# A change to a kernel

A Trainium2 kernel in Tile. Each change is traced through the code before it is run; then its result is given, and at the end why.

## The inputs

From the reference program:

~~~python
D_MODEL = 1024
BATCH = 1
SEQ = 256
DEPTH = 2
N_A_LAYERS = DEPTH // 2
N_B_LAYERS = DEPTH - N_A_LAYERS
LRU_WIDTH = 1280
LRU_BLOCK = 256
LRU_HEADS = LRU_WIDTH // LRU_BLOCK
CONV_WIDTH = 4
LRU_C = 8.0
N_HEADS = 8
N_KV_HEADS = 4
HEAD_DIM = 128
KV_GROUP = N_HEADS // N_KV_HEADS
MOBA_BLOCK = 256
MOBA_TOPK = 3
Q_CHUNK = 16
REL_BUCKETS = 32
REL_MAX_DIST = 128
D_FF = -(-8 * D_MODEL // (3 * 256)) * 256
RMS_EPS = 1e-6
NEG_INF = -1e30
PLE_DIM = 256
D_MIX = D_MODEL
MLA_HEADS = 8
MLA_NOPE = 64
MLA_ROPE = 32
MLA_V = 64
Q_LORA = 256
KV_LORA = 128
DIL_HEADS = 8
DIL_HEAD_DIM = 64
DIL_CONFIGS = ((128, 1), (512, 4), (2048, 16))
D_FF_2 = 2816
MACARON = 0.5
ROPE_THETA = 10000.0
EPS = 1e-6
Q_BLOCK = 128
NEG = -1e30
N_NORMS = 8
MLA_WIDTH = MLA_HEADS * MLA_V
DIL_WIDTH = DIL_HEADS * DIL_HEAD_DIM
N_IN = Q_LORA + KV_LORA + MLA_ROPE + 3 * DIL_WIDTH
_drawn_inputs = setup_inputs
def setup_inputs(seed=0):
    out = dict(first_inputs(seed))
    for name, value in second_inputs(seed + 1).items():
        if name != "x":
            out[name + "_2"] = value
    return out
def setup_inputs(seed=0):
    import zlib
    import numpy as np
    out = dict(_drawn_inputs(seed))
    spreads = {}
    factors = {'norm_mix': 8.0,
     'norm_ffn': 6.23,
     'lru_b_gates': 8.0,
     'kv_mod_b': 3.214,
     'kv_norm': 8.0,
     'rel_bias': 3.537,
     'q_norm_2': 8.0,
     'kv_norm_2': 4.403,
     'group_out_norm_2': 3.312}
    for name, (base, spread) in spreads.items():
        noise = np.random.default_rng([zlib.crc32(name.encode()), seed]).standard_normal(out[name].shape)
        drawn = base * np.exp(spread * noise) if base else spread * noise
        out[name] = __import__('jax').numpy.asarray(drawn.astype(out[name].dtype))
    for name, factor in factors.items():
        out[name] = (out[name] * factor).astype(out[name].dtype)
    return out
~~~

## The kernel

This version passes the check below. Parts that the changes do not touch are left out, as marked.

~~~python
import math
from bisect import insort
from contextlib import ExitStack
import numpy as np
import concourse.bass as bass
import concourse.bacc as bacc
import concourse.tile as tile
from concourse import mybir
from concourse.bass_utils import run_bass_kernel_spmd
FT = mybir.dt.float32
FR = mybir.dt.float32r
I32 = mybir.dt.int32
AF = mybir.ActivationFunctionType
OP = mybir.AluOpType
AX = mybir.AxisListType
P = 128
T = 256
D = 1024
KD = 8
# ... lines 20 to 23 left out
CH = 16
EPS = 1e-6
MASKED = -1e30
GRP = 6
def rows(a, k, cols):
    return a[k * P:(k + 1) * P, cols]
def span(n):
    return slice(n * P, (n + 1) * P)
class Phase:
    def __init__(self, kind, order, src, nk):
        self.kind, self.order, self.src, self.nk = kind, order, src, nk
        self.base = None
def dense(nu, nk, src, first=GRP):
# ... lines 37 to 41 left out
    return dense(nu, nk, src, first=0)
def moving(nk, src, units=1, width=4):
    return Phase("V", [(n * width + u, k) for n in range(units) for k in range(nk) for u in range(width)], src, nk)
# ... lines 45 to 65 left out
def gate_up(g, u, i):
    def src(a, n, k):
        j, c = divmod(n, 8)
        m = j * 4 + c % (4 if j < 5 else 2)
        return rows(a[u if c >= (4 if j < 5 else 2) else g][i], k, span(m))
    return moving(KD, src, 11)
def plan():
    ph = {}
    ph["lx"] = Phase("T", [(u, k) for k in range(4) for u in range(KL)]
                     + [(u, k) for v in range(0, KL, 2) for k in range(4, KD) for u in (v, v + 1)],
                     lambda a, u, k: rows(a["lru_w_in"][0], k, span(KL + u)), KD)
    ph["lg"] = Phase("T", [(h * 4 + u, k) for h in range(5) for u in range(4) for k in range(2)],
                     lambda a, n, k: rows(a["lru_w_gates"][0, n // 4], k, span(n % 4)), 2)
# ... lines 79 to 90 stand in the diff
        ph[f"b{l}gu0"] = gate_up("ffn_gate_2", "ffn_up_2", (l, 0))
        ph[f"b{l}dn0"] = moving(KF, lambda a, u, k, l=l: rows(a["ffn_down_2"][l, 0], k, span(u)), 1, 8)
        ph[f"b{l}vd"] = moving(KD, lambda a, u, k, l=l: rows(a["w_in_2"][l], k, slice(C2 + 1024 + u * P, C2 + 1152 + u * P)))
        ph[f"b{l}za"] = dense(6, KD, lambda a, u, k, l=l: rows(a["w_in_2"][l], k, z_cols(u)))
        ph[f"b{l}zb"] = inner(6, KD, lambda a, u, k, l=l: rows(a["w_in_2"][l], k, z_cols(6 + u)))
        ph[f"b{l}kn"] = inner(4, 1, lambda a, u, k, l=l: rows(a["w_kv_up_2"][l], k, kn_cols(u)))
        ph[f"b{l}vm"] = moving(1, lambda a, u, k, l=l: rows(a["w_kv_up_2"][l], k, v_cols(u)))
        ph[f"b{l}q"] = inner(8, 2, lambda a, u, k, l=l: rows(a["w_q_up_2"][l], k, q_cols(u)))
        ph[f"b{l}o"] = moving(8, lambda a, u, k, l=l: rows(a["w_out_2"][l], (k + 4) % 8, span(u)), 1, 8)
        ph[f"b{l}gu1"] = gate_up("ffn_gate_2", "ffn_up_2", (l, 1))
# ... lines 101 to 111 left out
def stream(a):
    out = np.zeros((NCH, P, CH, P), np.float32)
    for p in PLAN.values():
        for j, (u, k) in enumerate(p.order):
            c, b = divmod(p.base + j, CH)
            out[c, :, b, :] = p.src(a, u, k)
    return out.reshape(NCH, P, CH * P)
MODS = [("m", 0, 1), ("m", 0, 0), ("m", 0, 2), ("m", 0, 4), ("m", 0, 3), ("m", 0, 5),
        ("kv", 0, 0), ("kv", 0, 1),
        ("m", 1, 1), ("m", 1, 0), ("m", 1, 2), ("m", 1, 4), ("m", 1, 3), ("m", 1, 5)]
# ... lines 122 to 130 stand in the diff
def mod_stream(a):
    out = []
    for v, i in MOD_PART:
        kind, l, j = MODS[v]
# ... lines 135 to 142 stand in the diff
    return np.ascontiguousarray(np.concatenate(out))
def vec_list(a):
    return [("nm", a["norm_mix"]), ("nf", a["norm_ffn"]), ("kn", a["kv_norm"]), ("fn", a["final_norm"]),
            ("cw", a["lru_conv_w"]), ("cb", a["lru_conv_b"]), ("bg", a["lru_b_gates"]), ("lam", a["lru_lambda"]),
            ("c", a["c"]), ("mb", a["mod_b"]), ("kmb", a["kv_mod_b"]), ("ng", a["norm_gains_2"]),
            ("qn", a["q_norm_2"]), ("kvn", a["kv_norm_2"]), ("go", a["group_out_norm_2"])]
VEC_SIZES = [("nm", 16), ("nf", 16), ("kn", 8), ("fn", 8), ("cw", 40), ("cb", 10), ("bg", 20), ("lam", 10),
             ("c", 8), ("mb", 96), ("kmb", 16), ("ng", 128), ("qn", 4), ("kvn", 2), ("go", 16), ("cst", 16)]
# ... lines 151 to 198 left out
        self.real = None
        self.users = 0
        self.free_at = 0.0
class View:
    def __init__(self, mem, base, dims, off, part, dtype, chain):
        self.mem, self.base, self.dims, self.off = mem, base, dims, off
        self.part, self.dtype, self.chain = part, dtype, chain
# ... lines 206 to 210 left out
        part, off, dims = self.part, self.off, []
# ... lines 212 to 228 left out
    def bitcast(self, dt):
        return View(self.mem, self.base, self.dims, self.off, self.part, dt, self.chain + [("bitcast", dt)])
    def split(self, n):
        (size, st), = self.dims
        return View(self.mem, self.base, [(size // n, st * n), (n, st)], self.off, self.part, self.dtype,
                    self.chain + [("split", n)])
# ... lines 235 to 238 left out
    def flat(self):
        n = self.dims[0][0] * self.dims[1][0]
        return View(self.mem, self.base, [(n, 1)], self.off, self.part, self.dtype, self.chain + [("flat", None)])
    def to_broadcast(self, shape):
        v = View(self.mem, self.base, self.dims, self.off, self.part, self.dtype, self.chain + [("bc", shape)])
        v.dims = [(n, st if st and m == n else (st if m == n else 0)) for (m, st), n in zip(self.dims, shape[1:])]
        return v
    def region(self):
        return self.part[0], self.part[1], self.off, self.off + sum((n - 1) * st for n, st in self.dims) + 1
    def real(self):
        a = self.base(self.mem)
        for kind, x in self.chain:
            if kind == "idx":
                a = a[x]
            elif kind == "bitcast":
                a = a.bitcast(x)
            elif kind == "split":
                a = a.rearrange("p (a b) -> p a b", b=x)
            elif kind == "split_last":
                a = a.rearrange("p a (b c) -> p a b c", c=x)
            elif kind == "flat":
                a = a.rearrange("p a b -> p (a b)")
            else:
                a = a.to_broadcast(x)
        return a
# ... lines 264 to 283 left out
class Recorder:
# ... lines 285 to 294 left out
    def fixed(self, real, shape, dtype):
        m = Mem()
        m.real = real
        return self.view(m, lambda mem: mem.real, shape, dtype)
# ... lines 299 to 317 left out
    def add(self, eng, fn, writes, reads, cost, lat, after=None):
        o = Op()
        o.eng, o.fn, o.cost, o.lat = eng, fn, cost, lat
        o.seq, o.first, o.lead, o.table = len(self.ops), False, 1e9, None
# ... lines 322 to 349 left out
    def latest(self):
# ... lines 351 to 356 left out
        for o in reversed(self.ops):
            end = big
            for s in o.succ:
                lag = 0.0 if s.eng == o.eng == "tensor" else o.lat
                end = min(end, s.late - lag)
            for m in o.mems:
                f = first.get((m.tag, m.seq + len(self.slots[m.tag]) - 1))
                if f is not None and f.seq > o.seq:
                    end = min(end, f.late - o.lat)
            if o.eng == "tensor":
                if nxt is not None:
                    end = min(end, nxt.late)
                nxt = o
            o.late = -1e6 if o.first else end - o.cost
    def order(self):
# ... lines 372 to 378 left out
        pending = engines
# ... lines 380 to 392 left out
        def start_of(o, e):
# ... lines 394 to 402 left out
            for tag, ms in need.items():
                slots = self.slots[tag]
                _, done, first = self.count[tag]
# ... lines 406 to 411 left out
        total = len(self.ops)
# ... lines 413 to 416 left out
        table = {"exp", "sigmoid", "sqrt", "sin"}
        while total:
            best = None
            for e, lst in pending.items():
                tmin, cand = None, []
                for o in lst[:48]:
                    if o.late > reached + (min(lead, o.lead) if lead < 1e6 else lead):
                        continue
# ... lines 425 to 432 stand in the diff
                if tmin is None:
                    continue
                for t, o in cand:
                    if t <= tmin + 0.05:
                        break
                if best is None or t < best[0]:
                    best = (t, e, o)
            if best is None and lead < 1e6:
                lead = 1e9
                continue
            lead = self.LEAD
            if best is None:
# ... lines 445 to 455 stand in the diff
                o.end = t + clock.take(t, o.cost)
            free[e] = o.end
            if e == "tensor":
                reached = max(reached, o.late)
            if o.epoch is not None:
                left[o.epoch] -= 1
                now[2] = max(now[2], o.end + o.lat)
                while now[0] < len(self.epochs) and left[now[0]] == 0:
                    for tag, make in self.late_slots if now[0] == 0 else ():
                        self.slots[tag].append((now[2], len(self.slots[tag]) + 100, make))
# ... lines 466 to 492 left out
    def keep_busy(self, out, clock, a, b):
        bank = [s for s in self.slots["bank"] if s[0] <= a]
# ... lines 495 to 509 left out
TABLE_LOAD = 1.28
# ... lines 511 to 537 left out
class Engine:
    def __init__(self, rec, name):
        self.rec, self.name = rec, name
    def __getattr__(self, method):
        rec, name = self.rec, self.name
        def call(*args, after=None, slow=0.0, share=1, lead=1e9, **kw):
# ... lines 544 to 547 left out
            if method == "dma_start":
# ... lines 549 to 552 left out
                cost, lat = (0.1, 3.0) if name == "scalar" else (0.1 + n * 4 / 355e3, 2.5)
                lat += slow
            else:
                cost, lat = cost_of(name, method, out, reads, kw)
                cost /= share
            def fn():
                real = lambda v: v.real() if isinstance(v, View) else v
# ... lines 560 to 574 left out
class Halved:
# ... lines 576 to 579 left out
    def moved(self, k, part):
        return self.t[:, :, part, k * P:(k + 1) * P]
    def shape(self, ps):
# ... lines 583 to 588 stand in the diff
    def run(self, stop=None):
        with ExitStack() as ctx:
            self.memory(ctx)
# ... lines 592 to 596 left out
    def memory(self, ctx):
        tc, rec = self.tc, self.nc
        self.keep = ctx.enter_context(tc.tile_pool(name="keep", bufs=1))
        psum = ctx.enter_context(tc.tile_pool(name="psum", bufs=1, space=bass.MemoryType.PSUM))
        dram = ctx.enter_context(tc.tile_pool(name="dram", bufs=1, space=bass.MemoryType.DRAM))
        for tag, n, shape, dt, reserve in (("raw", 4, [P, CH * P], FT, None), ("whi", 5, [P, CH * P // 2], FR, None),
                                           ("wlo", 5, [P, CH * P // 2], FR, None), ("xhl", 1, [P, 2, 2, D], FR, None),
                                           ("sm", 32, [P, KL], FT, 2), ("n", 11, [P, 512], FT, 2),
                                           ("rb", 1, [P, T], FT, None), ("acc", 4, [P, T], FT, None),
                                           ("macc", 3, [P, D], FT, None)):
            rec.slot_tag(tag, [self.keep.tile(shape, dt, name=f"{tag}{i}") for i in range(n)], reserve)
# ... lines 608 to 613 stand in the diff
        self.opened = e
        pools, tc = self.pools, self.tc
        if e:
            self.part.close()
        self.part = pools.enter_context(ExitStack())
        pool = self.part.enter_context(tc.tile_pool(name=f"part{e}", bufs=1))
        for i, (m, shape, dt) in enumerate(self.nc.epochs[e]):
            m.real = pool.tile(shape, dt, name=f"part{e}_{i}")
    def const(self, shape, name, dt=FT):
        return self.nc.fixed(self.keep.tile(shape, dt, name=name), shape, dt)
# ... lines 624 to 627 left out
    def bank(self):
        return self.nc.slot("bank", [P, 512], FT)
    def tmp(self):
        return self.wide(T)
    def wide(self, n=512):
        return self.nc.slot("n", [P, 512], FT)[:, :n]
    def row(self):
        return self.nc.slot("macc", [P, D], FT)
# ... lines 636 to 641 left out
    def vec(self, name, i, n=1):
        o = VOFF[name] + i
        return self.vecs[:, o:o + n]
    def xn(self, t, h):
        return self.x[:, t, h * 512:(h + 1) * 512]
    def later(self, d, fn, mem=None, t=None, ks=()):
        self.pending.append((self.pe + d, fn, mem, t, ks))
    def run_due(self):
        due = [p for p in self.pending if p[0] <= self.pe]
        self.pending = [p for p in self.pending if p[0] > self.pe]
        for p in due:
            p[1]()
# ... lines 654 to 656 left out
        self.pending = [p for p in self.pending if not hit(p)]
# ... lines 658 to 673 left out
    def split(self, c):
        nc = self.nc
        while self.n_split <= min(c, 2 * NCH - 1):
            i = self.n_split
            self.prefetch(i // 2)
            n = CH * P // 2
            r = self.raw[i // 2][:, (i % 2) * n:(i % 2 + 1) * n]
            h, l = nc.slot("whi", [P, n], FR), nc.slot("wlo", [P, n], FR)
            step = n // 2 if self.fine else n
            for a in range(0, n, step):
                b = slice(a, a + step)
                nc.scalar.activation(h[:, b], r[:, b], AF.Copy)
                nc.vector.tensor_sub(l[:, b], r[:, b], h[:, b].bitcast(FT))
            self.w[i] = (h, l)
            self.n_split += 1
# ... lines 689 to 694 left out
    def mod(self, kind, l, j):
        v = MODS.index((kind, l, j))
        while any(w == v for w, _ in JOBS[self.n_job:]) or (self.job is not None and JOBS[self.n_job - 1][0] == v):
            for _ in self.job or self.start_job():
                pass
            self.job = None
        return self.mod_rows[v] if v in MOD_ROW else self.mods[:, v * 8:(v + 1) * 8]
    def start_job(self):
        v, i = JOBS[self.n_job]
# ... lines 704 to 710 stand in the diff
        self.nc.sync.dma_start(r, self.ins["wm"][MOD_PART[v, i] + part], slow=slow)
        return r
    def mod_col(self, v):
        nc = self.nc
        m = self.small(KD)
        for part in range(4):
            raw = self.mod_raw(v, 0, part, 0.0)
            for s in range(2):
                k = part * 2 + s
                w = raw[:, s * D:(s + 1) * D]
                nc.vector.tensor_tensor_reduce(w, w, self.crow, 1.0, 0.0, op0=OP.mult, op1=OP.add,
                                               accum_out=m[:, k:k + 1])
# ... lines 723 to 760 stand in the diff
            self.nc.tensor.matmul(ps[32 * s:32 * s + 32], self.cs[:, k:k + 1].to_broadcast([P, 32]),
                                  raw[:, s * 512:(s + 1) * 512], start=(part == 0), stop=(part == 1))
    def mod_pe(self, v, i):
# ... lines 764 to 785 stand in the diff
        m = self.small(4)
        nc.vector.tensor_reduce(m, pt.split(P)[:, :, ::32], axis=AX.X, op=OP.add)
        self.mod_done(v, m, 4 * i, 4)
    def mod_done(self, v, sums, o, n):
        nc = self.nc
        kind, l, j = MODS[v]
        b = self.vec("kmb", j * 8 + o, n) if kind == "kv" else self.vec("mb", l * 48 + j * 8 + o, n)
        m = self.mods[:, v * 8 + o:v * 8 + o + n]
        nc.vector.tensor_add(m, sums, b)
# ... lines 795 to 800 stand in the diff
        return g
    def mm3(self, ps, w, x, k, start, stop, shared=False):
        (wh, wl), mm = w, self.nc.tensor.matmul
        ps = x.shape(ps)
        kw = {"skip_group_check": True} if shared else {}
        mm(ps, wh, x.moved(k, 0), start=start, stop=False, **kw)
        mm(ps, wh, x.moved(k, 1), start=False, stop=False, **kw)
        mm(ps, wl, x.moved(k, 0), start=False, stop=stop, **kw)
        self.pe += 0.36
        self.run_due()
    def units(self, name, x, evict, each=1):
        for _ in self.steps(name, x, evict, each=each):
# ... lines 813 to 819 stand in the diff
            if u not in ps:
                b = u - u % each
                first = b not in ps
                ps[u] = self.bank() if first else ps[b][:, T:]
                seen[u] = 0
# ... lines 825 to 833 stand in the diff
        nk = p.nk
        cut = 0 if tail is None else nk - tail
        order = [(k, t, h) for k in range(cut) for t in range(2) for h in range(halves)]
        order += [(k, t, h) for t in range(2) for h in range(halves) for k in range(cut, nk)]
        ps, w = {}, {}
        mm = self.nc.tensor.matmul
        for k, t, h in order:
            if (k, h) not in w:
                w[k, h] = self.block(p.base + ((unit * nk + k) * halves + h) * 4, 4)
            if (t, h) not in ps:
                ps[t, h] = self.bank()
# ... lines 845 to 847 left out
            mm(o, x.held(at(k), t, 0), wl, start=False, stop=False)
            mm(o, x.held(at(k), t, 1), wh, start=False, stop=(k == nk - 1))
            self.pe += 0.68
# ... lines 851 to 858 stand in the diff
            self.nc.tensor.transpose(xt[:, j * P:(j + 1) * P], src[:, j * P:(j + 1) * P], self.ident)
        return xt
    def spread(self, t, xt, outs, k0, by_scalar=False):
        nc = self.nc
        n = xt.shape[1] // P
        for dst, g, sh in outs:
            u = xt[:, :n * P]
            bc = lambda c: c[:, k0:k0 + n, None].to_broadcast([P, n, P])
            if by_scalar:
                v = self.wide(n * P)
                for j in range(n):
# ... lines 870 to 881 stand in the diff
            nc.vector.tensor_sub(lo, u, hi.bitcast(FT))
# ... lines 883 to 889 stand in the diff
        nc = self.nc
        if first:
            nc.scalar.activation(acc, src, AF.Square)
        else:
            s = self.tmp()
            nc.scalar.activation(s, src, AF.Square)
            nc.vector.tensor_add(acc, acc, s)
    def squares(self, n):
        acc = (self.acc_tile(), self.acc_tile()) if n > 1 else (self.acc_tile(),)
        def add(k, src):
            if k == n - 1:
                self.sumsq(acc[-1], src, True)
            else:
                self.sumsq(acc[0], src, k == 0)
# ... lines 904 to 907 left out
        ps = self.bank()
        m = self.small(2 * n)
        first = None
        for i, (acc, f) in enumerate(accs):
# ... lines 912 to 917 left out
        for i, (acc, f) in enumerate(accs):
# ... lines 919 to 929 left out
    def rstd(self, ss, f, eps=EPS):
        nc = self.nc
        c, m, r = self.small(1), self.small(1), self.small(1)
        if isinstance(eps, View):
            nc.vector.scalar_tensor_tensor(c, ss[:, 0:1], f, eps, op0=OP.mult, op1=OP.add)
        else:
            nc.vector.tensor_scalar(c, ss[:, 0:1], f, eps, op0=OP.mult, op1=OP.add)
        nc.vector.scalar_tensor_tensor(m, ss[:, 1:2], f, c, op0=OP.mult, op1=OP.add)
        nc.gpsimd.tensor_tensor(r, m, self.mhalf[:, :1], op=OP.pow)
        return r, m
    def square(self, src, ss, h):
        self.nc.scalar.activation(self.wide(src.shape[1]), src, AF.Square, accum_out=ss[:, h:h + 1])
# ... lines 942 to 949 left out
    def add_gated(self, g, then):
        nc = self.nc
        ss = {}
        def evict(t, h, ps):
            v = self.wide()
            nc.vector.tensor_mul(v, ps, g[:, h * 512:(h + 1) * 512])
            nc.vector.tensor_add(self.xn(t, h), self.xn(t, h), v)
            if h == 0:
                ss[t] = self.small(2)
            self.square(self.xn(t, h), ss[t], h)
            if h == 1:
                then(t, ss[t])
        return evict
    def add_normed(self, g, f, then, eps=None):
        nc = self.nc
        ss, held = {}, {}
        def evict(t, h, ps):
            if h == 0:
                ss[t], held[t] = self.small(2), []
            self.square(ps, ss[t], h)
            v = self.wide()
            nc.vector.tensor_mul(v, ps, g[:, h * 512:(h + 1) * 512])
            held[t].append(v)
            if h == 1:
                self.add_scaled(t, held[t], self.rstd(ss[t], f, eps[t] if eps else EPS)[0], then)
        return evict
    def add_scaled(self, t, v, r, then):
        s2 = self.small(2)
        for i in range(2):
            self.nc.vector.scalar_tensor_tensor(self.xn(t, i), v[i], r, self.xn(t, i), op0=OP.mult, op1=OP.add)
            self.square(self.xn(t, i), s2, i)
        then(t, s2)
    def modulate(self, outs, d=3.4):
        def then(t, ss):
            r = self.rstd(ss, 1.0 / D)[0]
            srcs = []
            for h in range(2):
                v = self.wide()
                self.nc.vector.tensor_scalar(v, self.xn(t, h), r, None, op0=OP.mult)
                srcs.append(v)
            self.turn_x(t, srcs, outs, d)
        return then
    def gained(self, outs, d=3.6):
        self.r, self.mean = {}, {}
        r, mean = self.r, self.mean
        def then(t, ss):
            r[t], mean[t] = self.rstd(ss, 1.0 / D)
            self.turn_x(t, [self.xn(t, 0), self.xn(t, 1)], outs, d)
        return then
    def body(self):
        nc, ins = self.nc, self.ins
        self.raw, self.w = {}, {}
        self.n_raw = self.n_split = self.n_job = 0
# ... lines 1003 to 1009 stand in the diff
        self.x = self.const([P, 2, D], "x")
        for t in range(2):
            nc.scalar.dma_start(self.x[:, t], ins["x"][t], slow=3.0)
        self.ident = self.const([P, P], "ident")
        nc.gpsimd.dma_start(self.ident, ins["ident"])
        self.ones = self.const([P, P], "ones")
        nc.vector.memset(self.ones, 1.0).first = True
        self.halves = self.const([P, P], "halves")
        nc.vector.memset(self.halves, 0.5)
        nc.idle = lambda bank: self.nc0.tensor.matmul(bank[:, :P], self.ones.real(), self.ones.real(), start=True,
# ... lines 1020 to 1022 left out
        self.mods = self.const([P, 8 * NMOD], "mods")
        self.cs = self.const([P, 8], "cs")
# ... lines 1025 to 1030 left out
        nc.scalar.activation(th, c, AF.Tanh, scale=0.5)
        nc.vector.scalar_tensor_tensor(out, th, 1.0, c, op0=OP.add, op1=OP.mult)
        nc.vector.tensor_scalar(out, out, 0.5, None, op0=OP.mult)
    def block1(self):
# ... lines 1035 to 1038 left out
        through = [b.flat()[:, :CH * P] for b in self.lru_tiles]
# ... lines 1040 to 1045 left out
        for t in range(2):
            ss = self.small(2)
            for i in range(2):
                self.square(self.xn(t, i), ss, i)
            r = self.rstd(ss, 1.0 / D)[0]
            for i in range(2):
                v = self.wide()
                nc.vector.tensor_scalar(v, self.xn(t, i), r, None, op0=OP.mult)
                xt[t, i] = self.transposed(v)
        g, sh = (self.mods[:, v * 8:(v + 1) * 8] for v in range(2))
        def ready(i):
# ... lines 1057 to 1063 stand in the diff
            raw = [self.mod_raw(v, 1, part, 0.0, through[2 * v + part]) for part in range(2)]
            for part in range(2):
                self.later(3.0 + 4 * v + 2 * part, lambda ps=ps, raw=raw[part], part=part: self.mod_products(ps, raw, part))
            self.later(5.1 + 4 * v, lambda v=v, ps=ps: self.mod_sums(v, 1, ps))
        self.prefetch(3)
        self.later(13.9, lambda: ready(1), h.mem, None, range(4, KD))
# ... lines 1070 to 1079 left out
        nc.scalar.activation(z, z, AF.Exp, scale=-1.0)
# ... lines 1081 to 1096 left out
    def lru(self, h):
        nc = self.nc
        sp4, nsp8 = self.decay()
        xc, tt, ig, q = self.lru_tiles
# ... lines 1101 to 1137 left out
        for u in self.steps("ly", h, gelu):
            if u == 0:
                nc.scalar.activation(tt, tt, AF.Sqrt, scale=0.25)
            i = u
            nc.vector.tensor_mul(ig[:, i], ig[:, i], tt[:, i])
            hs = self.tmp()
            nc.vector.tensor_tensor_scan(hs, q[:, i], ig[:, i], 0.0, op0=OP.mult, op1=OP.add)
            y = self.tmp()
            nc.vector.tensor_mul(y, hs, zs[:, i])
            self.hilo(yh[:, i], y)
# ... lines 1148 to 1156 stand in the diff
        hid = Halved(self.tl([2, 2, FF], FR))
        gg = {}
        def put(j, t, v, n):
            self.later(1.3, lambda: self.turned(t, v, [(hid, None, None)], 4 * j), hid.mem, t, range(4 * j, 4 * j + n))
        def evict(unit):
            j, up = divmod(unit, 2)
            col = lambda t: r[t] if r else None
            def gate(t, ps):
                n = ps.shape[1]
                v = self.wide(n)
                if r:
                    hr = self.small(1)
                    nc.vector.tensor_scalar(hr, r[t], 0.5, None, op0=OP.mult)
                    nc.scalar.activation(v, ps, AF.Tanh, scale=hr)
                else:
                    nc.scalar.activation(v, ps, AF.Tanh, scale=0.5)
                nc.vector.scalar_tensor_tensor(v, v, 1.0, ps, op0=OP.add, op1=OP.mult)
                return v
            def product(t, v, ps):
                if r:
                    nc.vector.scalar_tensor_tensor(v, ps, r[t], v, op0=OP.mult, op1=OP.mult)
                else:
                    nc.vector.tensor_mul(v, v, ps)
            def go(t, h, ps):
                if unit == 10:
                    v = gate(t, ps[:, :T])
                    product(t, v, ps[:, T:])
                    put(j, t, v, 2)
                elif up:
                    v = gg.pop(t)
                    product(t, v, ps)
                    put(j, t, v, 4)
                else:
                    gg[t] = gate(t, ps)
            return go
# ... lines 1192 to 1194 left out
    def ffn1(self, l, h):
# ... lines 1196 to 1202 left out
        if l == 0:
            self.moba_memory()
            then = self.modulate([(h, self.mod("kv", 0, 1), self.mod("kv", 0, 0)),
                                  (self.hq, self.mod("m", 1, 1), self.mod("m", 1, 0))], 9.5)
            out = h, self.hq
        else:
# ... lines 1209 to 1211 left out
            def then(t, ss):
                r = self.rstd(ss, 1.0 / D)[0]
                s2 = self.small(2)
                for i in range(2):
                    nc.vector.scalar_tensor_tensor(self.xn(t, i), self.xn(t, i), r, fn[:, i * 512:(i + 1) * 512],
                                                   op0=OP.mult, op1=OP.mult)
                    self.square(self.xn(t, i), s2, i)
                after(t, s2)
# ... lines 1220 to 1223 left out
        ps = self.bank()
# ... lines 1225 to 1252 left out
    def relative_bias(self):
        nc, ins = self.nc, self.ins
        m, rel = self.row(), self.small(8)[:33]
        oh, row = m[:33, :384], m[:8, 512:896]
# ... lines 1257 to 1259 left out
        ps = self.bank()
        nc.tensor.matmul(ps[:8, :384], rel, oh, start=True, stop=True)
        nc.scalar.activation(row, ps[:8, :384], AF.Copy)
        self.rows = nc.fixed(self.scr, [8, 384], FT)
        nc.gpsimd.dma_start(self.rows, row)
    def bias_tiles(self):
        nc = self.nc
        flip = self.wide(P)
        nc.gpsimd.dma_start(flip, self.ins["flip"], lead=25.0)
        for pair in range(4):
            b = self.wide()
            for i in range(2):
                src = bass.AP(tensor=self.scr.tensor, offset=self.scr.offset + (2 * pair + i) * 384, ap=[[1, P], [1, T]])
                dst = b[:, i * T:(i + 1) * T]
                nc.add("gpsimd", lambda dst=dst, src=src: self.nc0.gpsimd.dma_start(dst.real(), src), [dst], [self.rows],
                       0.5, 2.2).lead = 25.0
            ps = self.bank()
            nc.tensor.matmul(ps, flip, b, start=True, stop=True)
# ... lines 1278 to 1284 stand in the diff
        self.bias, self.kT, self.vn, self.qT = self.tl([8, T]), self.tl([4, T]), self.tl([2, 512]), self.tl([8, T])
        self.hq, self.oh = Halved(self.tl([2, 2, D], FR)), self.tl([KD, 2 * T], FR)
    def moba(self, hk, hq):
        nc = self.nc
        bias, kT, vn, qT, oh = self.bias, self.kT, self.vn, self.qT, self.oh
        self.bias_tiles()
        self.embed(1)
        def keep(dst):
            return lambda u, ps: nc.scalar.activation(dst[:, u], ps, AF.Copy)
        self.natural("kv", hk, lambda t, h, ps: keep(vn)(t, ps), tail=None)
        self.units("kk", hk, keep(kT))
        def head(u):
            g = u // 2
            ps = []
            def o(v, w):
                ps.append(self.bank())
                self.weighted((ps[0][:, :T], v, w))
            yield from self.attention(qT[:, u], kT[:, g], lambda s: vn[:, s, g * P:(g + 1) * P],
                                      (bias[:, u, P:], bias[:, u]), P ** -0.5, o)
            t = self.tmp()
            nc.vector.tensor_copy(t, ps[0][:, :T])
            self.hilo(oh[:, u], t)
        self.pipeline(head(u) for u in self.steps("aq", hq, keep(qT)))
        gate = self.mod("m", 1, 2)
# ... lines 1309 to 1314 stand in the diff
        for g in gens:
            if g is not None:
                live.append(g)
            live = [x for x in live if next(x, self) is not self]
        while live:
            live = [x for x in live if next(x, self) is not self]
    def rope_tables(self):
        nc, ins = self.nc, self.ins
# ... lines 1323 to 1327 left out
        nc.gpsimd.dma_start(pi, bass.AP(tensor=pos.tensor, offset=pos.offset, ap=[[0, P], [1, T]]))
        nc.vector.tensor_copy(pf, pi)
        cst = lambda i: self.vec("cst", i)
        magic = 12582912.0
        two_pi = 2.0 * math.pi
        parts = []
# ... lines 1334 to 1366 left out
    def ffn2(self, l, i, h):
# ... lines 1368 to 1378 left out
        then = self.gained([(h, self.gain(l, 6 if i else 2), None)])
# ... lines 1380 to 1404 left out
        for t, parts in enumerate(((0,), (1, 2))):
# ... lines 1406 to 1414 left out
    def mixer(self, l, h):
# ... lines 1416 to 1444 left out
        def z(u, ps):
# ... lines 1446 to 1456 left out
            if i < 4:
                if i % 2 == 0:
                    held[i] = ps
                else:
                    dst = (qd, kd)[i // 2]
# ... lines 1462 to 1494 left out
        def heads(i, j):
# ... lines 1496 to 1500 left out
            if j == 3:
                for t in range(2):
                    o, ss, m, r = om[i][:, :, t], self.small(1), self.small(1), self.small(1)
# ... lines 1504 to 1535 left out
        then = self.gained([(hn, self.gain(l, 4), None)])
# ... lines 1537 to 1539 left out
    def embed(self, l):
        nc = self.nc
        ph = Tall(nc.slot("wlo", [P, CH * P // 2], FR).split(2 * T))
        for k in range(2):
            v = self.tmp()
            nc.gpsimd.dma_start(v, self.ins["pt"][:, l * 2 + k], lead=40.0)
            self.hilo(ph.t[:, k], v)
        def evict(t, i, ps):
            v = self.wide()
            nc.scalar.activation(v, ps, AF.Copy, scale=0.5)
            if (l, t) not in self.embedded:
                self.embedded[l, t] = nc.fixed(self.pls[2 * l + t], [P, D], FT)
            nc.gpsimd.dma_start(self.embedded[l, t][:, i * 512:(i + 1) * 512], v)
        self.natural(f"b{l}pl", ph, evict, halves=2)
    def ple(self, l, h):
        nc = self.nc
        r = self.r
        pl = [self.row() for _ in range(2)]
# ... lines 1558 to 1561 left out
        hr, ss = {}, {}
        hn = None if l else self.xhl()
        after = None if l else self.gained([(hn, self.gain(1, 0), None)])
        def gate(i):
            def evict(t, _, ps):
                if i == 0:
                    hr[t], ss[t] = self.small(1), self.small(2)
                    nc.vector.tensor_scalar(hr[t], r[t], 0.5, None, op0=OP.mult)
                th, u = self.wide(), pl[t][:, half(i)]
                nc.scalar.activation(th, ps, AF.Tanh, scale=hr[t])
                nc.vector.scalar_tensor_tensor(u, th, 1.0, u, op0=OP.add, op1=OP.mult)
                self.square(u, ss[t], i)
                nc.vector.tensor_mul(u, u, grow[:, half(i)])
                if i == 0:
                    return
                rt = self.rstd(ss[t], 1.0 / D)[0]
                if l == 0:
                    self.add_scaled(t, [pl[t][:, half(0)], u], rt, after)
                    return
                for j in range(2):
                    nc.vector.scalar_tensor_tensor(self.xn(t, j), pl[t][:, half(j)], rt, self.xn(t, j), op0=OP.mult,
                                                   op1=OP.add)
                    nc.sync.dma_start(self.out[t * P:(t + 1) * P, half(j)], self.xn(t, j))
            return evict
        for i in range(2):
            self.natural(f"b{l}pg", h, gate(i), unit=i, tail=None)
# ... lines 1588 to 1594 stand in the diff
    return {
        "ws": stream(a),
        "wm": mod_stream(a),
        "vec": np.ascontiguousarray(np.concatenate(cols, axis=1)),
        "x": np.ascontiguousarray(a["x"][0].reshape(2, P, D)),
        "pt": np.ascontiguousarray(a["p_2"][:, 0].transpose(0, 2, 1).reshape(4, P, T).transpose(1, 0, 2)),
        "pos": np.ascontiguousarray(a["positions_2"].reshape(1, T)),
        "rel": np.concatenate([a["rel_bias"].T, np.full((1, 8), MASKED, np.float32)]),
        "onehot": onehot_rows(),
        "masks": masks(),
        "ident": np.eye(P, dtype=np.float32),
# ... lines 1606 to 1612 stand in the diff
    a = {k: np.asarray(v) for k, v in inputs.items()}
    nc = bacc.Bacc("TRN2", target_bir_lowering=False, num_devices=1)
    data = {f"in_{k}_dram": v for k, v in arrays(a).items()}
    ins = {k: nc.dram_tensor(f"in_{k}_dram", s, I32 if k == "pos" else FT, kind="ExternalInput").ap()
           for k, s in IN_SHAPES.items()}
    out = nc.dram_tensor("out_0_dram", OUT_SHAPE, FT, kind="ExternalOutput").ap()
    with tile.TileContext(nc) as tc:
        Program(tc, ins, out).run()
    r = run_bass_kernel_spmd(nc, [data], core_ids=[0])
    return np.ascontiguousarray(r.results[0]["out_0_dram"].reshape(1, T, D))
~~~

## The check

Each version is built for the chip and then run in the instruction-level simulator with its race detector on. The run must end, and the outputs must be finite and agree with the reference within bounds. A version can fail by a data race, a semaphore race, a deadlock, NaN or inf, wrong values, a read of memory that it has not written, or a refusal by the build. The simulator fills memory that was never written with NaN and refuses most reads of bytes that still belong to an earlier tile. Tile gives a tile its slot at its first write; tiles of one tag take their slots in the order in which the code first writes them, while other ready work may be reordered; a deadlock over slots is found when the kernel is built.

## Change 1, to the kernel above

~~~diff
--- before.py
+++ after.py
@@ -79,12 +79,13 @@
     ph["ly"] = inner(KL, KD, lambda a, u, k: rows(a["lru_w_in"][0], k, span(u)))
     ph["lo"] = moving(KL, lambda a, u, k: rows(a["lru_w_out"][0], k, span(u)), 1, 8)
     for l in range(2):
-        ph[f"b{l}pl"] = moving(2, lambda a, u, k, l=l: rows(a["w_ple_2"][l], k, span(u)), 1, 8)
         if l == 1:
+            ph["b1pl"] = moving(2, lambda a, u, k: rows(a["w_ple_2"][1], k, span(u)), 1, 8)
             ph["kv"] = moving(KD, lambda a, u, k: rows(a["w_kv"], k, span(4 + u)))
             ph["kk"] = dense(4, KD, lambda a, u, k: rows(a["w_kv"], k, span(u)))
             ph["aq"] = dense(KD, KD, lambda a, u, k: rows(a["attn_w_q"][0], k, span(u)))
             ph["ao"] = moving(KD, lambda a, u, k: rows(a["attn_w_o"][0], k, span(u)), 1, 8)
+            ph["b0pl"] = moving(2, lambda a, u, k: rows(a["w_ple_2"][0], k, span(u)), 1, 8)
         ph[f"gu{l}"] = gate_up("ffn_w_gate", "ffn_w_up", l)
         ph[f"dn{l}"] = moving(KF, lambda a, u, k, l=l: rows(a["ffn_w_down"][l], k, span(u)), 1, 8)
     for l in range(2):
@@ -122,9 +123,9 @@
 NMOD = len(MODS)
 MOD_PE = (0, 1, 2, 3, 4)
 MOD_ROW = (2, 5, 10, 13)
-JOBS = [(0, 0), (1, 0), (0, 1), (1, 1), (2, 0), (2, 1), (3, 0), (3, 1), (4, 0), (4, 1)]
+JOBS = [(0, 0), (1, 0), (0, 1), (1, 1), (3, 0), (4, 0), (3, 1), (4, 1), (2, 0), (2, 1)]
 JOBS += [(v, 0) for v in (6, 7, 8, 9, 5, 10, 11, 12, 13)]
-JOB_AT = [0, 0, 0, 0, 5, 5, 5, 5, 5, 5, 18, 22, 26, 30, 35, 41, 46, 51, 66]
+JOB_AT = [0, 0, 0, 0, 0, 0, 0, 0, 5, 5, 22, 26, 29, 32, 36, 42, 47, 52, 66]
 MOD_PART = {}
 for _v, _i in JOBS:
     MOD_PART[_v, _i] = sum(2 if v in MOD_PE else 4 for v, i in MOD_PART)
@@ -135,8 +136,6 @@
         w = (a["kv_mod_w"] if kind == "kv" else a["mod_w"][l])[:, j * D:(j + 1) * D]
         if v in MOD_PE:
             w = w[:, i * 512:(i + 1) * 512].reshape(2, 4, P, 512)
-        elif v in MOD_ROW:
-            w = w.reshape(4, 2, P, D)
         else:
             w = w.T.reshape(4, 2, P, D)
         out.append(w.transpose(0, 2, 1, 3).reshape(-1, P, 2 * D))
@@ -425,8 +424,6 @@
                     t = start_of(o, e)
                     if t is None:
                         continue
-                    if o.table and not o.table & table:
-                        t += TABLE_LOAD
                     cand.append((t, o))
                     if tmin is None or t < tmin:
                         tmin = t
@@ -445,11 +442,12 @@
                 raise RuntimeError("no instruction can go: " + str({e: [(o.seq, [m.tag for m in o.mems if m.real is None]) for o in l[:3]]
                                                                     for e, l in pending.items() if l}))
             t, e, o = best
+            total -= 1
+            pending[e].remove(o)
+            load = TABLE_LOAD if o.table and not o.table & table else 0.0
+            o.start, o.end = t, t + load + o.cost
             if o.table:
                 table = table & o.table or set(o.table)
-            total -= 1
-            pending[e].remove(o)
-            o.start, o.end = t, t + o.cost
             if e == "tensor":
                 if self.idle and free[e] and t - free[e] > 1.0:
                     self.keep_busy(out, clock, free[e], t - 0.5)
@@ -583,6 +581,7 @@
         return ps.split(P)
 class Program:
     TAIL = 5
+    BORDER = 8.0
     def __init__(self, tc, ins, out):
         self.tc, self.nc0, self.ins, self.out = tc, tc.nc, ins, out
         self.nc = Recorder(tc.nc)
@@ -608,6 +607,7 @@
         rec.slot_tag("bank", [psum.tile([P, 512], FT, name=f"bank{i}") for i in range(8)], 1)
         self.scr = dram.tile([8, 384], FT, name="scr")
         self.pls = dram.tile([4, P, D], FT, name="pls")
+        self.modr = dram.tile([4, D], FT, name="modr")
     def enter(self, e):
         if e <= self.opened:
             return
@@ -704,7 +704,7 @@
         self.n_job += 1
         if v in MOD_PE:
             return self.mod_pe(v, i)
-        return self.mod_row(v) if v in MOD_ROW else self.mod_col(v)
+        return self.mod_col(v)
     def mod_raw(self, v, i, part, slow, r=None):
         if r is None:
             r = self.nc.slot("raw", [P, CH * P], FT)
@@ -723,38 +723,6 @@
             if part < 3:
                 yield
         self.mod_done(v, m, 0, KD)
-    def mod_row(self, v):
-        nc = self.nc
-        acc = self.row()
-        bias = None
-        for part in range(4):
-            raw = self.mod_raw(v, 0, part, 0.0)
-            if part == 3:
-                bias = [self.mod_bias(v, h) for h in range(2)]
-            for s in range(2):
-                k = part * 2 + s
-                w, col = raw[:, s * D:(s + 1) * D], self.cs[:, k:k + 1]
-                if k == 0:
-                    nc.vector.tensor_scalar(acc, w, col, None, op0=OP.mult)
-                else:
-                    nc.vector.scalar_tensor_tensor(acc, w, col, acc, op0=OP.mult, op1=OP.add)
-            if part < 3:
-                yield
-        for h in range(2):
-            self.row_sum(v, h, acc[:, h * 512:(h + 1) * 512], self.ones if MODS[v][2] == 2 else self.halves, acc,
-                         bias[h])
-    def mod_bias(self, v, h):
-        b = self.wide()
-        i = 9 + MOD_ROW.index(v)
-        self.nc.sync.dma_start(b[:1], self.ins["rows"][i:i + 1, h * 512:(h + 1) * 512])
-        return b
-    def row_sum(self, v, h, acc, by, out, b):
-        nc = self.nc
-        nc.vector.tensor_add(acc[:1], acc[:1], b[:1])
-        ps = self.bank()
-        nc.tensor.matmul(ps, by, acc, start=True, stop=True)
-        nc.scalar.activation(out[:, h * 512:(h + 1) * 512], ps, AF.Copy)
-        self.mod_rows[v] = out
     def mod_products(self, ps, raw, part):
         for s in range(4):
             k = part * 4 + s
@@ -764,22 +732,15 @@
         ps = self.bank()
         raw = self.mod_raw(v, i, 0, 0.0)
         yield
-        bias = self.mod_bias(v, i) if v in MOD_ROW else None
         last = self.mod_raw(v, i, 1, 0.0)
         self.mod_products(ps, raw, 0)
         yield
         self.mod_products(ps, last, 1)
-        self.mod_sums(v, i, ps, bias)
-    def mod_sums(self, v, i, ps, bias=None):
+        self.mod_sums(v, i, ps)
+    def mod_sums(self, v, i, ps):
         nc = self.nc
         acc = self.wide()
         nc.scalar.activation(acc, ps, AF.Copy)
-        if v in MOD_ROW:
-            if i == 0:
-                self.mod_rows[v] = self.row()
-            self.row_sum(v, i, acc, self.vec("cst", 6 if MODS[v][2] == 2 else 7).to_broadcast([P, P]),
-                         self.mod_rows[v], bias)
-            return
         pt = self.bank()
         for j in range(4):
             nc.tensor.transpose(pt[:, j * P:(j + 1) * P], acc[:, j * P:(j + 1) * P], self.ident)
@@ -795,6 +756,20 @@
         if (kind == "kv" and j == 1) or (kind == "m" and j in (1, 4)):
             g = self.vec("kn", o, n) if kind == "kv" else self.vec("nm" if j == 1 else "nf", l * 8 + o, n)
             nc.vector.scalar_tensor_tensor(m, m, 1.0, g, op0=OP.add, op1=OP.mult)
+        if v in MOD_ROW:
+            if j == 5:
+                nc.vector.tensor_scalar(m, m, 0.5, None, op0=OP.mult)
+            i = MOD_ROW.index(v)
+            if o == 0:
+                self.mod_dram[v] = nc.fixed(self.modr[i], [1, D], FT)
+            dst = bass.AP(tensor=self.modr.tensor, offset=self.modr.offset + i * D + o * P, ap=[[1, P], [P, n]])
+            row = self.mod_dram[v][:, o * P:(o + n) * P]
+            nc.add("gpsimd", lambda: self.nc0.gpsimd.dma_start(dst, m.real()), [row], [m], 0.6, 3.0)
+            if o + n == KD:
+                self.mod_rows[v] = self.row()
+                src = bass.AP(tensor=self.modr.tensor, offset=self.modr.offset + i * D, ap=[[0, P], [1, D]])
+                out = self.mod_rows[v]
+                nc.add("gpsimd", lambda: self.nc0.gpsimd.dma_start(out.real(), src), [out], [self.mod_dram[v]], 0.6, 3.0)
     def fixed_row(self, i):
         g, r = self.row(), self.ins["rows"]
         self.nc.gpsimd.dma_start(g, bass.AP(tensor=r.tensor, offset=r.offset + i * D, ap=[[0, P], [1, D]]))
@@ -813,7 +788,7 @@
             pass
     def steps(self, name, x, evict, at=lambda k, u: k, each=1):
         p = PLAN[name]
-        seen, ps = {}, {}
+        seen, ps, done = {}, {}, []
         for j, (u, k) in enumerate(p.order):
             self.fine = j < (48 if name == "lx" else 32)
             w = self.block(p.base + j)
@@ -825,9 +800,14 @@
             seen[u] += 1
             self.flush(x.mem, at(k, u), None)
             self.mm3(ps[u][:, :T], w, x, at(k, u), seen[u] == 1 and first, seen[u] == p.nk, each > 1)
-            if seen[u] == p.nk:
-                evict(u, ps[u][:, :T])
-                yield u
+            if seen[u] < p.nk:
+                continue
+            done.append(u)
+            if each == 1 or all(seen.get(v, 0) == p.nk for v in range(u - u % each, u - u % each + each)):
+                for v in done:
+                    evict(v, ps[v][:, :T])
+                    yield v
+                done = []
         self.fine = False
     def natural(self, name, x, evict, unit=0, halves=1, tail=0, at=lambda k: k):
         p = PLAN[name]
@@ -851,8 +831,8 @@
             if k == nk - 1:
                 evict(t, h, o)
             self.run_due()
-    def turned(self, t, src, outs, k0=0):
-        self.spread(t, self.transposed(src), outs, k0)
+    def turned(self, t, src, outs, k0=0, by_scalar=False):
+        self.spread(t, self.transposed(src), outs, k0, by_scalar)
     def transposed(self, src):
         xt = self.bank()[:, :src.shape[1]]
         for j in range(src.shape[1] // P):
@@ -870,12 +850,12 @@
                     a = slice(j * P, (j + 1) * P)
                     nc.scalar.activation(v[:, a], u[:, a], AF.Identity, scale=g[:, k0 + j:k0 + j + 1],
                                          bias=sh[:, k0 + j:k0 + j + 1])
-                u, g, sh = v, None, None
-            if g is not None:
+                u = v
+            elif g is not None:
                 v = self.wide(n * P)
                 nc.vector.tensor_mul(v.split(P), u.split(P), bc(g))
                 u = v
-            if sh is not None:
+            if sh is not None and not by_scalar:
                 nc.vector.tensor_add(u.split(P), u.split(P), bc(sh))
             hi, lo = (dst.t[:, t, i, k0 * P:(k0 + n) * P] for i in range(2))
             nc.scalar.activation(hi, u, AF.Copy)
@@ -883,7 +863,7 @@
     def turn_x(self, t, srcs, outs, d):
         def go():
             for h in range(2):
-                self.turned(t, srcs[h], outs, 4 * h)
+                self.turned(t, srcs[h], outs, 4 * h, outs[0][2] is not None)
         for dst, _, _ in outs[:1]:
             self.later(d, go, dst.mem, t, range(KD))
     def sumsq(self, acc, src, first=False):
@@ -1003,7 +983,7 @@
         self.job = None
         self.fine = False
         self.pe, self.pending = 0.0, []
-        self.mod_rows = {}
+        self.mod_rows, self.mod_dram = {}, {}
         self.embedded = {}
         self.vecs = self.const([P, NVEC], "vecs")
         nc.scalar.dma_start(self.vecs, ins["vec"])
@@ -1057,7 +1037,7 @@
             for t in range(2):
                 self.spread(t, xt[t, i], [(h, g, sh)], 4 * i, by_scalar=t == 1)
         ready(0)
-        self.n_job = 4
+        self.n_job = 8
         self.prefetch(1)
         for v in range(2):
             ps = self.bank()
@@ -1148,9 +1128,24 @@
         self.c_row()
         gate = self.mod("m", 0, 2)
         h = self.xhl()
-        then = self.modulate([(h, self.mod("m", 0, 4), self.mod("m", 0, 3))], 8.0)
+        through = [b.flat()[:, :CH * P] for b in (tt, ig, q, xc)]
+        parts = [(v, i, part) for i in range(2) for v in (3, 4) for part in range(2)]
+        raw = {}
+        def load(n):
+            for x in parts[len(raw):n]:
+                raw[x] = self.mod_raw(*x, 0.0, through[len(raw)] if len(raw) < 4 else None)
+        load(4)
+        then = self.modulate([(h, *(self.mods[:, v * 8:(v + 1) * 8] for v in (3, 4)))], self.BORDER)
         self.natural("lo", Tall(yh), self.add_gated(gate, then), halves=2, tail=self.TAIL)
-        self.embed(0)
+        load(8)
+        for i in range(2):
+            for v in (3, 4):
+                ps = self.bank()
+                for part in range(2):
+                    self.mod_products(ps, raw[v, i, part], part)
+                    self.pe += 1.06
+                    self.run_due()
+                self.mod_sums(v, i, ps)
         return h
     def hidden(self, name, h, r=None):
         nc = self.nc
@@ -1278,7 +1273,7 @@
             for i in range(2):
                 nc.scalar.activation(self.bias[:, 2 * pair + i], ps[:, i * T:(i + 1) * T], AF.Copy)
     def c_row(self):
-        self.crow = self.fixed_row(13)
+        self.crow = self.fixed_row(9)
         self.silu(self.crow, self.crow, self.row())
     def moba_memory(self):
         self.epoch()
@@ -1309,6 +1304,7 @@
         h = self.xhl()
         then = self.modulate([(h, self.mod("m", 1, 4), self.mod("m", 1, 3))])
         self.natural("ao", Tall(oh), self.add_gated(gate, then), halves=2, tail=self.TAIL)
+        self.embed(0)
         return h
     def pipeline(self, gens):
         live = []
@@ -1588,7 +1584,7 @@
         return hn
 IN_SHAPES = {"ws": (NCH, P, CH * P), "wm": (4 * NMOD, P, 2 * D), "vec": (P, NVEC), "x": (2, P, D),
              "pt": (P, 4, T), "pos": (1, T), "rel": (33, 8), "onehot": (33, 384), "masks": (P, 2 * T),
-             "ident": (P, P), "flip": (P, P), "rows": (14, D)}
+             "ident": (P, P), "flip": (P, P), "rows": (10, D)}
 OUT_SHAPE = (T, D)
 def arrays(a):
     cols = [v.reshape(-1, P).T for _, v in vec_list(a)] + [const_cols()]
@@ -1606,7 +1602,6 @@
         "flip": np.ascontiguousarray(np.eye(P, dtype=np.float32)[::-1]),
         "rows": np.ascontiguousarray(np.concatenate(
             [a["norm_gains_2"][:, 1::2].reshape(8, D), a["final_norm"].reshape(1, D)]
-            + [a["mod_b"][MODS[v][1]].reshape(6, D)[MODS[v][2]:MODS[v][2] + 1] for v in MOD_ROW]
             + [a["c"].reshape(1, D)])),
     }
 def kernel(**inputs):
~~~

### Trace

1. The hunks in order.
- plan: "b1pl" now sits before "kv" and "b0pl" after "ao"; weight stream order only.
- JOBS, JOB_AT: jobs (3,*) and (4,*) move ahead of (2,*); MOD_PART offsets follow.
- mod_stream: gate vectors 5, 10, 13 are packed transposed.
- Scheduler: the table load moves from candidate time to op cost.
- `BORDER = 8.0`; a DRAM tile `modr` [4, D].
- start_job: non-PE jobs all use mod_col; mod_row, mod_bias and row_sum go.
- mod_done: gate rows are written to `modr`, then read back broadcast into a "macc" slot.
- steps: evictions wait for the whole group sharing a bank.
- turned/spread/turn_x: a by_scalar route (ScalarE Identity with scale and bias columns).
- block1: `n_job = 8`. lru: the mods of 3 and 4 are computed by hand after "lo"; embed(0) moves to the end of moba.
- rows shrinks to 10, with c at index 9.

2. Plan order against use. moba calls `self.embed(1)` before `self.natural("kv", ...)`, and the plan has b1pl, kv, kk, aq, ao. embed(0) comes after `self.natural("ao", ...)`, and b0pl follows ao, before gu1. The sequences agree.

3. Do MOD_PART and mod_stream agree? Both walk JOBS insertion order. The sizes are 2 for v in MOD_PE and 4 otherwise: (0,0) at 0, (1,0) at 2, (0,1) at 4, (1,1) at 6, (3,0) at 8, (4,0) at 10, (3,1) at 12, (4,1) at 14, (2,0) at 16. Vectors 5, 10, 13 take `w.T.reshape(4, 2, P, D)`, where a partition is an output and the free axis is the input. mod_col multiplies by `self.crow` and sums along the free axis, which suits that layout.

4. The rows input: 8 + 1 + 1 = 10 and `fixed_row(9)` is c. Right.

5. Gate rows through DRAM. For v = 2, mod_done runs with o = 0, n = 4 and with o = 4, n = 4. The destination is offset i*D + o*128 with [[1,P],[P,n]], so element (p, j) lands at o*128 + j*128 + p, which is output index (o+j)*128 + p. The read uses [[0,P],[1,D]]. It is recorded when `o + n == KD`, and it reads `mod_dram[v]`, of which both halves are recorded writes. The captured dst, m, src and out are locals bound once per call. The factor 0.5 for j == 5 replaces `self.halves`. SBUF to DRAM and back by DMA is legal, and the semaphore wait between them is Tile's. This closes.

6. The macc tag has 3 slots. crow now lives until job 13. At that time crow, row 10 and row 13 may be held: three. In relative_bias crow, row 5 and m may be held: three. The other holders' code is partly left out; nothing printed exceeds three.

7. steps with each = 2: unit u waits until `all(seen.get(v, 0) == p.nk ...)`. For "lx", pairs (v, v+1) finish together at k = 7, so both are evicted after the second. As recorded, no reader touches a bank with an open partner. For each == 1 it evicts at once, as before.

8. Spread by_scalar: `u = v` without clearing sh, then `sh is not None and not by_scalar` prevents a second addition. turn_x passes by_scalar only if `outs[0][2] is not None`, and gained passes None. The callers from modulate give sh for every output. Values agree.

9. Now lru: who writes mods columns 24..39 (v = 3, 4) before they are read? `self.n_job = 8` in block1 skips jobs 0 to 7, among them (3,0), (4,0), (3,1), (4,1). Earlier the call was `self.mod("m", 0, 4)`, which ran unfinished jobs before returning. The new line takes `self.mods[:, v * 8:(v + 1) * 8]` bare. The only writers are the four `self.mod_sums(v, i, ps)` in the loop after `natural("lo", ...)`. So the order rests on the delay BORDER.

10. Timing of the reader. add_gated calls `then(t, ss[t])` at h == 1. modulate's then calls `turn_x(..., d)`, which does `self.later(d, go, ...)`, due at pe + 8.0. For "lo", nk = KL = 10, tail = 5, cut = 5. The tail order is t0h0 k5..9, t0h1 k5..9, t1h0 k5..9, t1h1 k5..9, each adding `self.pe += 0.68`. then(0) runs at t0h1 k9; call that pe E. go(0) is due at E + 8.0. The remaining 10 trips add 6.8, so natural ends at E + 6.8, with go(0) still pending. then(1) runs at that last trip, making go(1) due at E + 14.8.

11. The loop by hand. `load(8)` adds no pe in printed lines. i = 0, v = 3:
- part 0: products, pe = E + 7.86, run_due: 7.86 < 8.0, nothing.
- part 1: products, pe = E + 8.92, run_due: `p[0] <= self.pe` holds, so go(0) runs here.

Only after that comes `self.mod_sums(3, 0, ps)`. So go(0) is recorded before any write to the mods of 3 or 4. In go, both halves h = 0, 1 are turned with k0 = 0 and 4, and the ScalarE line reads `scale=g[:, k0 + j:k0 + j + 1]`, `bias=sh[...]` with g = columns 24..31 and sh = columns 32..39. Last trip: i = 1, v = 4, part 1 gives E + 15.28. go(1) runs there too (14.22 after part 0, 15.28 after part 1), before `mod_sums(4, 1)`, which writes the upper halves of the mods of 4.

12. Could anything else delay go(0)? `flush` on h.mem comes only with a consumer and would make it earlier. mod_done is the only printed writer of self.mods, with o and v from jobs or from `mod_sums` calls by hand; outside the loop, vectors 3 and 4 are in no remaining job and in no other printed call. The lines after `self.cs = self.const(...)` are partly left out; no printed line clears mods. The recorder sees the read first, so the later tensor_add into those columns is a write after a read, and no scheduling can put it before.

13. The rest of lru: the four through-tiles are at least 2048 columns (10 × 256 = 2560), and their loads follow recorded reads of tt, ig, q, xc. Four further raw slots are needed, each freed by its products. No trouble there on printed lines.

14. Weighing. The certain fault on every schedule is step 11: the ScalarE scale and bias operands of h for t = 0 are columns of the mods tile that were never written at that point. The tile has a slot of its own, so the build has no evident reason to object. The simulator should meet a read of unwritten bytes, filled with NaN; NaN in the output would be only the consequence. The forecast is a read of never-written memory, with NaN as the neighbouring reading.

Verdict before the run: it reads memory that it has not written, or goes out of bounds (chance of passing: 5 in 100).

### Result

The version read memory that it had not written, or went out of bounds.

~~~text
RuntimeError: Attempt to read data for sbuf tensor mods_146 (id: 78) accessed memory that's uninitialized
~~~

## Trying a fix

Steps 9 to 11 found it: `mods_146` is the `mods` tile, whose columns 24 to 39 `go(0)` reads before any `mod_sums`. `BORDER = 8.0` must exceed 15.28, the last `run_due` after E; 20.0 keeps the loop and its loads as they stand.

~~~diff
--- before.py
+++ after.py
@@ -582,5 +582,5 @@
 class Program:
     TAIL = 5
-    BORDER = 8.0
+    BORDER = 20.0
     def __init__(self, tc, ins, out):
         self.tc, self.nc0, self.ins, self.out = tc, tc.nc, ins, out
~~~

`go(0)` falls due at E + 20.0 and `go(1)` at E + 26.8, beyond the loop's last `run_due` at E + 15.28, so all four `mod_sums` are recorded first. The next consumer of `h` likely flushes both. Four "n" tiles stay held longer, out of 11, while each `mod_sums` takes one more. A fault in the round trip through `modr` may still lie behind this one; passing is the likelier outcome. Chance of passing: 77 in 100.

The patched version passed the check.

The run confirms that the early read is gone; the patched version was not run on a chip. The patch cures the fault: the four `mod_sums` now come before the turns that read their columns. It gives up recording `go(0)` between the products, though its first half needs only the columns of `i == 0`. The order still hangs on a counted delay, so enough added products would call for a larger `BORDER`. That a consumer flushes both turns is a guess at left-out lines, marked as likely.

## Why change 1 failed

A read recorded before its write is not made to follow it. The lines of `Recorder.add` that would set this order are left out, but the uninitialized read agrees with the rule, and so does the pass once the writes are recorded first. Before the change, `self.mod("m", 0, 4)` and `self.mod("m", 0, 3)` protected columns 24 to 39 of `mods` by running outstanding jobs first.

A chip would be harmed (not run): the Trainium skill's page "ScalarE: Activation LUTs" states that scale and bias are applied to every input element, so leftover SBUF bytes would enter `h`.

The trace in hindsight. The forecast of the trace was right. Step 11 decided it, with steps 9 and 10 supplying the missing writer and the due times. The second early read, `go(1)` before `mod_sums(4, 1)`, whose columns 36 to 39 it reads, is gone in the patched version too, where it is due at E + 26.8. The failing run settles that the build accepts the early read. Steps 6, 7 and 13 rested partly on left-out lines: other holders of "macc", which phases use `each` = 2, and the shapes of `self.lru_tiles`. The patched version's pass speaks for them together and tests none of them alone.

To carry over. When a call that computes a value on demand is replaced by a bare slice of its buffer and the reader is deferred by a counted delay, sum the counter up to each check and see whether the reader is recorded before the writer.
